# A change to a kernel

A Trainium2 kernel in Tile. Each change is traced through the code before it is run; then its result is given, and at the end why.

## The inputs

From the reference program:

~~~python
D_MODEL = 1024
BATCH = 1
SEQ = 512
DEPTH = 1
CHUNK = 64
Q_BLOCK = 128
N_HEADS_A = 4
HEAD_DIM_A = 128
D_QK_A = 2 * N_HEADS_A * HEAD_DIM_A
D_V_A = 2 * N_HEADS_A * HEAD_DIM_A
D_CONV = D_MODEL
CONV_WIDTH = 3
N_BUCKETS = 32
MAX_DISTANCE = 128
N_GROUPS = 4
EXPERTS_PER_GROUP = 8
N_EXPERTS = N_GROUPS * EXPERTS_PER_GROUP
TOP_K = 2
D_EXPERT = 512
MOE_BLOCK = 512
LN_EPS = 1e-5
RMS_EPS = 1e-6
DEEPNORM_ALPHA = (2.0 * DEPTH) ** 0.25
DEEPNORM_BETA = (8.0 * DEPTH) ** -0.25
N_IN = 2 * D_QK_A + D_V_A + 3 * D_CONV + 2 * D_MODEL
SPLITS = (D_QK_A, 2 * D_QK_A, 2 * D_QK_A + D_V_A,
          2 * D_QK_A + D_V_A + D_CONV, 2 * D_QK_A + D_V_A + 2 * D_CONV,
          2 * D_QK_A + D_V_A + 3 * D_CONV, 2 * D_QK_A + D_V_A + 3 * D_CONV + D_MODEL)
kernel_name = 'hybrid_diffattn_shortconv_hiermoe_deepnorm'
~~~

The reference program's inputs, by name, type and shape:

~~~text
x: float32 [1, 512, 1024]
ln_in_g: float32 [1024]
ln_in_b: float32 [1024]
w_in: float32 [1, 1024, 8192]
b_gate: float32 [1, 2, 1024]
lambda_q: float32 [1, 2, 128]
lambda_k: float32 [1, 2, 128]
subln_g: float32 [1, 256]
rel_bias: float32 [32, 4]
conv_w: float32 [1, 3, 1, 1024]
w_a_proj: float32 [1, 1024, 1024]
w_b_proj: float32 [1, 1024, 1024]
w_o: float32 [1, 1024, 1024]
ln1_g: float32 [1, 1024]
ln1_b: float32 [1, 1024]
w_group: float32 [1, 1024, 4]
b_group: float32 [1, 4]
w_sub: float32 [1, 4, 1024, 8]
b_sub: float32 [1, 4, 8]
w_gate_e: float32 [1, 32, 1024, 512]
w_up_e: float32 [1, 32, 1024, 512]
w_down_e: float32 [1, 32, 512, 1024]
ln2_g: float32 [1, 1024]
ln2_b: float32 [1, 1024]
~~~

## The kernel

This version passes the check below. Parts that the changes do not touch are left out, as marked.

~~~python
from contextlib import ExitStack
import numpy as np
import concourse.bass as bass
import concourse.tile as tile
from concourse import mybir
from concourse._compat import with_exitstack
from concourse.masks import make_identity
F32 = mybir.dt.float32
F32R = mybir.dt.float32r
BF = mybir.dt.bfloat16
I32 = mybir.dt.int32
AF = mybir.ActivationFunctionType
OP = mybir.AluOpType
AX = mybir.AxisListType
PE, ACT, DVE = mybir.EngineType.PE, mybir.EngineType.Activation, mybir.EngineType.DVE
PSUM = bass.MemoryType.PSUM
DRAM = bass.MemoryType.DRAM
S, D = 512, 1024
NT = S // 128
KC = D // 128
H = 4
NE, DE = 32, 512
ALPHA = 2.0 ** 0.25
# ... lines 24 to 29 left out
NP = NE // 2
AHEAD = 14
@with_exitstack
def block(ctx: ExitStack, tc, a, out, dump=None, stop=None):
# ... lines 34 to 36 left out
    small = ctx.enter_context(tc.tile_pool(name="small", bufs=1))
    dram = ctx.enter_context(tc.tile_pool(name="dram", bufs=1, space=DRAM))
    mix = ExitStack()
    work = mix.enter_context(tc.tile_pool(name="work", bufs=2))
    def page(name, shape=(128, 2048), dt=F32):
        return pages.tile(list(shape), dt, name=name, tag="pg")
# ... lines 43 to 50 left out
    def rows_of(w):
        return w.rearrange("(k p) c -> p k c", p=128)
    def rsqrt_steps(dst, src, eps, scale, name):
        v = work.tile([128, 1], F32, name=name + "_v")
        i = work.tile([128, 1], I32, name=name + "_i")
        t = work.tile([128, 1], F32, name=name + "_t")
        y = i.bitcast(F32)
        nc.vector.tensor_scalar(v, src, scale, eps, op0=OP.mult, op1=OP.add)
        yield
        nc.vector.tensor_scalar(i, v.bitcast(I32), -0.5, float(0x5F3759DF), op0=OP.mult, op1=OP.add)
        yield
        for three in (3.0, 12.0):
            nc.vector.scalar_tensor_tensor(t, y, v, y, op0=OP.mult, op1=OP.mult)
            yield
            nc.vector.scalar_tensor_tensor(y, t, -three, y, op0=OP.add, op1=OP.mult)
            yield
        nc.vector.scalar_tensor_tensor(t, y, v, y, op0=OP.mult, op1=OP.mult)
        yield
        nc.vector.tensor_scalar(t, t, -1.0 / 8192, 768.0 / 8192, op0=OP.mult, op1=OP.add)
        yield
        nc.vector.tensor_mul(dst, y, t)
        yield
    def together(*gens, until=None):
        gens = list(gens)
        while gens and (until is None or until in gens):
            gens = [g for g in gens if next(g, "end") != "end"]
        return gens
    HALF = (slice(0, 512), slice(512, 1024))
    def norm_stats(t):
        st = work.tile([128, 4, 6], F32, name="ln_st")
        for i in range(2):
            nc.vector.bn_stats(st[:, i], t[:, HALF[i]])
        return st[:, 0:2]
    def norm_steps(st):
        mv = work.tile([128, 2], F32, name="ln_mv")
        rs = work.tile([128, 1], F32, name="ln_rs")
        nc.vector.bn_aggr(mv, st)
        yield mv, rs
        yield from rsqrt_steps(rs, mv[:, 1:2], 1e-5, 1.0, "ln")
# ... lines 90 to 93 left out
    def layer_norm(t, g, b, st, lead, *others):
        steps = norm_steps(st)
        mv, rs = next(steps)
        for _ in range(lead):
# ... lines 98 to 105 left out
    early = mix.enter_context(tc.tile_pool(name="early", bufs=1))
# ... lines 107 to 118 left out
    ident = small.tile([128, 128], F32, name="ident")
# ... lines 120 to 122 left out
    class Unit:
        def __init__(self, src, name):
            self.src, self.name = src, name
        def load(self):
            self.raw = page("raw_" + self.name, (128, KC, 256))
            nc.sync.dma_start(self.raw, self.src)
        def split(self, eng=nc.vector, first=nc.vector):
# ... lines 130 to 141 left out
    wa, wb, wo = rows_of(a["w_a_proj"][0]), rows_of(a["w_b_proj"][0]), rows_of(a["w_o"][0])
# ... lines 143 to 161 left out
    def one_expert(ev, kind, n, t=None):
        if kind == "d":
            t = page(f"over{kind}{n}", (128, 2, D)) if t is None else t
            src = a["w_down_e"][0].rearrange("e (j p) c -> e p j c", p=128)[bass.ds(ev, 1), :, 2 * n:2 * n + 2]
        else:
            t = page(f"over{kind}{n}", (128, 4, DE)) if t is None else t
            src = a[{"g": "w_gate_e", "u": "w_up_e"}[kind]][0].rearrange("e (p k) f -> e p k f", k=KC)
            src = src[bass.ds(ev, 1), :, 4 * n:4 * n + 4]
        nc.sync.dma_start(t, src)
        return t
    class Experts:
        sequence = [*range(2, NP), 0, 1]
        def __init__(self):
            self.free, self.next, self.tiles = 0, 0, {}
            two = "(h g s) (p k) f -> s h p g k f"
            self.g, self.u = (a[n][0].rearrange(two, h=2, g=2, k=KC) for n in ("w_gate_e", "w_up_e"))
# ... lines 178 to 184 stand in the diff
            while self.free and self.next < len(self.order):
# ... lines 186 to 200 stand in the diff
    ps_mm = mix.enter_context(tc.tile_pool(name="ps_mm", bufs=3, space=PSUM))
    ps_lg = mix.enter_context(tc.tile_pool(name="ps_lg", bufs=2, space=PSUM))
    ps_tp = mix.enter_context(tc.tile_pool(name="ps_tp", bufs=2, space=PSUM))
    ps_pv = mix.enter_context(tc.tile_pool(name="ps_pv", bufs=1, space=PSUM))
    for j in range(3):
        units[j].load()
        nc.sync.dma_start(u(j + 1), x_rows[j + 1])
    state["load"] = 3
    UTH = [page(f"uth{i}", (128, 4, S), F32R) for i in range(2)]
    UTL = [page(f"utl{i}", (128, 4, S), F32R) for i in range(2)]
    uth = lambda k: UTH[k // 4][:, k % 4, :]
    utl = lambda k: UTL[k // 4][:, k % 4, :]
    def transpose_split(src, dst_h, dst_l, tt):
        for i in range(2):
            ps = ps_tp.tile([128, 512], F32, name="tp")
            for k in range(4):
                nc.tensor.transpose(ps[:, k * 128:(k + 1) * 128],
                                    src[:, (i * 4 + k) * 128:(i * 4 + k + 1) * 128], ident)
# ... lines 219 to 223 left out
    def tok_group(unit, lh, ll, tt, dst):
        ps = ps_mm.tile([128, 512], F32, name="mm")
        o = ps[:, 0:256]
        sl = slice(tt * 128, (tt + 1) * 128)
# ... lines 228 to 235 left out
    def normalize_apart(t, mv, rs, g, b):
        nb = work.tile([128, 1], F32, name="ln_nb")
# ... lines 238 to 245 left out
    def input_steps(tt):
        steps = norm_steps(norm_stats(u(tt)))
# ... lines 248 to 330 left out
    ps = ps_tp.tile([128, 512], F32, name="tp")
# ... lines 332 to 335 left out
    ps = ps_tp.tile([128, 512], F32, name="tp")
    nc.tensor.matmul(ps[:, 0:1], ones[0:1, :], lam2[:, 3:4])
    nc.vector.tensor_copy(nlam, ps[:, 0:1])
    ps = ps_tp.tile([128, 512], F32, name="tp")
# ... lines 340 to 346 left out
    def attention(h, qb):
# ... lines 348 to 370 left out
        ps = ps_tp.tile([128, 512], F32, name="tp")
# ... lines 372 to 387 left out
        ps = ps_tp.tile([128, 512], F32, name="tp")
        sl = slice(qb * 128, (qb + 1) * 128)
# ... lines 390 to 416 left out
    def col_group(unit, c, xh, xl, dst):
        ps = ps_mm.tile([128, 512], F32, name="mm")
        sl = slice(c * 128, (c + 1) * 128)
# ... lines 420 to 426 left out
    for tt in range(NT):
# ... lines 428 to 432 left out
    for tt in range(NT):
# ... lines 434 to 439 left out
        for kind in range(2):
# ... lines 441 to 476 left out
    iota1 = small.tile([128, 128], F32, name="iota1")
    nc.gpsimd.iota(iota1, pattern=[[1, 128]], base=1, channel_multiplier=0,
                   allow_small_or_imprecise_dtypes=True)
    desc = small.tile([128, NE], F32, name="desc")
# ... lines 481 to 487 stand in the diff
    row1 = small.tile([128, 1], F32, name="row1")
    nc.gpsimd.iota(row1, pattern=[[0, 1]], base=1, channel_multiplier=1,
                   allow_small_or_imprecise_dtypes=True)
    pairs = small.tile([NP, NP], BF, name="pairs")
    nc.gpsimd.tensor_copy(pairs, ident[0:NP, 0:NP])
    expert_no = small.tile([128, NE], F32, name="expert_no")
    nc.gpsimd.iota(expert_no, pattern=[[1, 8], [8, 4]], base=0, channel_multiplier=0,
                   allow_small_or_imprecise_dtypes=True)
    def router_weights():
        byk = lambda ps: ps[:, 0:288].rearrange("p (k c) -> p c k", c=36)
        t = att.tile([128, KC, 36], F32, name="wb", tag="p", bufs=3)
        nc.gpsimd.tensor_tensor(t, wr, pcol[:, 50:58].unsqueeze(2).to_broadcast([128, KC, 36]), op=OP.mult)
        nc.gpsimd.tensor_tensor(wr, wr, pcol[:, 42:50].unsqueeze(2).to_broadcast([128, KC, 36]), op=OP.mult)
        for w, to in ((t, None), (wr, wsum)):
            ps = ps_tp.tile([128, 512], F32, name="tp")
            nc.tensor.matmul(ps[:, 0:288], ones, w.rearrange("p k c -> p (k c)"))
            if to is None:
# ... lines 505 to 509 left out
    iota2 = early.tile([128, 64], F32, name="iota2")
    for i in range(2):
        nc.gpsimd.tensor_copy(iota2[:, 32 * i:32 * i + 32], iota1[:, 32 - 32 * i:64 - 32 * i])
    XH, XL = [], []
    part = lambda t, tt: t[tt // 2][:, tt % 2, :]
    RK = small.tile([128, NT, NE], F32, name="rk")
    G = small.tile([128, NT, NE], F32, name="g")
# ... lines 517 to 523 stand in the diff
    czh, czl = Late("czh", F32R).at, Late("czl", F32R).at
    for j in range(4):
        T = page(f"conv{j}", (128, 4, S))
        def after_cc(c, o):
            nc.scalar.copy(T[:, c], o)
        def after_ch(c, o):
# ... lines 530 to 533 left out
            nc.scalar.activation(y, z, AF.Identity, scale=tap(2))
            nc.vector.scalar_tensor_tensor(y[:, 1:], z[:, :S - 1], tap(1), y[:, 1:],
                                           op0=OP.mult, op1=OP.add)
            nc.vector.scalar_tensor_tensor(y[:, 2:], z[:, :S - 2], tap(0), y[:, 2:],
                                           op0=OP.mult, op1=OP.add)
# ... lines 539 to 561 left out
    gb_1 = page("gb_1", (128, 2, D))
# ... lines 563 to 584 left out
            stats[tt] = work.tile([128, 4, 6], F32, name="ln_st")
# ... lines 586 to 589 left out
    rows, gates, norms = {}, {}, {}
    def turn_x(tt, j):
        if j == 0:
            rows[tt] = att.tile([128, KC, 128], F32, name="xt", tag="p", bufs=3)
        ps = ps_tp.tile([128, 512], F32, name="tp")
        for k in range(2):
            nc.tensor.transpose(ps[:, k * 128:(k + 1) * 128],
                                u(tt)[:, (j * 2 + k) * 128:(j * 2 + k + 1) * 128], ident)
        nc.scalar.copy(rows[tt][:, 2 * j:2 * j + 2], ps[:, 0:256].rearrange("p (k t) -> p k t", k=2))
    def logits(tt, j):
        if j == 0:
            rows[tt, "logits"] = ps_pv.tile([128, 256], F32, name="pv")
        for k in range(2 * j, 2 * j + 2):
            nc.tensor.matmul(rows[tt, "logits"][:, 0:36], rows[tt][:, k, :], wr[:, k, :],
                             start=(k == 0), stop=(k == KC - 1))
    def norm_x(tt):
        steps = norm_steps(stats[tt])
        mv, rs = next(steps)
        yield
        yield from steps
        nb = work.tile([128, 1], F32, name="ln_nb")
# ... lines 611 to 618 stand in the diff
            XL.append(page(f"xl{tt}", (128, 2, D), F32R))
        xk = u(tt).rearrange("t (p k) -> t k p", k=KC)
        h, l = (part(t, tt).rearrange("t (k p) -> t k p", k=KC) for t in (XH, XL))
        nc.scalar.copy(h, xk)
# ... lines 623 to 629 left out
    def gate_steps(tt):
        L = work.tile([128, 36], F32, name="L", bufs=1)
        rs, nb = norms[tt]
        nc.vector.scalar_tensor_tensor(L, wsum, nb, rbias, op0=OP.mult, op1=OP.add)
        yield
        nc.vector.scalar_tensor_tensor(L, rows[tt, "logits"][:, 0:36], rs, L, op0=OP.mult, op1=OP.add)
        yield
        w = work.tile([128, 16], F32, name="rw")
# ... lines 638 to 648 left out
        nc.scalar.activation(t4, L[:, 0:4], AF.Exp, bias=col(1), accum_out=col(2))
# ... lines 650 to 654 left out
        nc.vector.tensor_add(grouped(ms), grouped(L[:, 4:36]), no.unsqueeze(2).to_broadcast([128, 4, 8]))
        yield
        for i in range(2):
# ... lines 658 to 663 left out
            nc.vector.tensor_scalar(oh[i], desc, col(6 + i), None, op0=OP.is_equal)
            yield
            if i == 0:
                nc.vector.scalar_tensor_tensor(ms, oh[0], 3 * NEG, ms, op0=OP.mult, op1=OP.add)
# ... lines 668 to 681 stand in the diff
        big = mw.tile([128, NT, 384], F32R, name="S", bufs=1).bitcast(F32)
        ta, tb, tc_, td = (big[:, :, i * NP:(i + 1) * NP] for i in range(4))
        nc.gpsimd.tensor_scalar(ta, A, 32.5, -64.0, op0=OP.is_gt, op1=OP.mult)
        nc.gpsimd.tensor_scalar(ta, ta, 32.0, None, op0=OP.add)
# ... lines 686 to 689 left out
        nc.vector.scalar_tensor_tensor(tc_, tc_, 64.0, B, op0=OP.add, op1=OP.add)
        nc.vector.scalar_tensor_tensor(tc_, B, 0.5, tc_, op0=OP.is_gt, op1=OP.mult)
        nc.vector.tensor_tensor(td, B, CAP[:, 1::2].unsqueeze(1).to_broadcast([128, NT, NP]), op=OP.is_le)
        nc.vector.tensor_mul(ta, ta, tb)
# ... lines 694 to 700 stand in the diff
        nc.gpsimd.memset(CAP[:, 0::2], 64.0)
        nc.vector.tensor_scalar(CAP[:, 1::2], CNT[:, 0::2], 32.5, 32.0, op0=OP.is_lt, op1=OP.mult)
        nc.vector.tensor_scalar(CAP[:, 1::2], CAP[:, 1::2], 64.0, None, op0=OP.add)
        nc.gpsimd.memset(CAP[:, 2 * first:2 * first + 4], 64.0)
        nc.vector.tensor_scalar(SEL, CNT[0:1, 0::2], 32.5, None, op0=OP.is_lt)
    def ratio(tt):
        w, _ = gates[tt]
        nc.scalar.activation(w[:, 9:10], w[:, 8:9], AF.Exp)
    def weight_steps(tt):
        w, oh = gates.pop(tt)
        col = lambda i: w[:, i:i + 1]
        g = experts.view(G[:, tt, :])
        nc.vector.scalar_tensor_tensor(col(10), col(9), 1.0, col(2), op0=OP.add, op1=OP.mult)
# ... lines 714 to 725 left out
    last = NT - 1
    first = experts.sequence[0]
# ... lines 728 to 730 left out
    def first_slots(tt):
        r = RK[:, tt, 2 * first:2 * first + 4].rearrange("p (i j) -> p i j", j=2)
        for j, ranks in enumerate((iota2, iota1[:, 0:64])):
            nc.vector.tensor_tensor(S0[:, tt, :, 64 * j:64 * j + 64], ranks.unsqueeze(1).to_broadcast([128, 2, 64]),
                                    r[:, :, j:j + 1].to_broadcast([128, 2, 64]), op=OP.is_equal)
    def dispatch_first():
        banks = [(ps_lg if i < 2 else ps_mm).tile([128, 512], F32, name="lg" if i < 2 else "mm")
                 for i in range(4)]
        for t in banks:
            nc.tensor.matmul(t, onesb, tri[:, 0:1].to_broadcast([128, 512]), start=True, stop=False)
        return banks
    def add_tile(banks, tt):
        r = S0[:, tt].rearrange("p i s -> p (i s)")
        for x in (XH, XL):
            for k in range(KC):
                o = banks[k // 2][:, (k % 2) * 256:(k % 2) * 256 + 256]
                end = tt == last and x is XL and k % 2 == 1
                nc.tensor.matmul(o, part(x, tt)[:, k * 128:(k + 1) * 128], r, start=False, stop=end)
                if end:
                    for i in (k - 1, k):
                        scale_shift(XG[:, i], banks[k // 2][:, (i % 2) * 256:(i % 2) * 256 + 256], i, i % 2)
    def scale_shift(dst, src, k, vector=False):
        g, b = xcol[:, 0, k:k + 1], xcol[:, 1, k:k + 1]
        if vector:
            nc.vector.tensor_scalar(dst, src, g, b, op0=OP.mult, op1=OP.add)
        else:
# ... lines 757 to 796 stand in the diff
    together(gate_steps(last))
    rank(last)
# ... lines 799 to 804 stand in the diff
    nc.gpsimd.tensor_add(GP, of_pair(G)[:, :, :, 0], of_pair(G)[:, :, :, 1])
    if dump:
        dump("rk", RK.rearrange("p t e -> p (t e)"), 0)
        dump("g", G.rearrange("p t e -> p (t e)"), 0)
    mix.close()
    work = ctx.enter_context(tc.tile_pool(name="late", bufs=2))
    mw = ctx.enter_context(tc.tile_pool(name="mw", bufs=2))
    ps_y = ctx.enter_context(tc.tile_pool(name="ps_y", bufs=1, space=PSUM))
    ps_x = ctx.enter_context(tc.tile_pool(name="ps_x", bufs=4, space=PSUM))
    ps_gu = ctx.enter_context(tc.tile_pool(name="ps_gu", bufs=1, space=PSUM))
    GU = [ps_gu.tile([128, DE], F32, name=f"gu{i}") for i in range(2)]
    Y = [ps_y.tile([128, 512], F32, name=f"y{i}") for i in range(2)]
    bank = lambda: ps_x.tile([128, 512], F32, name="x")
    disp = {first // 2: XG}
    weight = {first + i: W0[:, 3 * i:3 * i + 1] for i in range(2)}
    def dispatch(j):
        SO = mw.tile([128, NT, 384], F32R, name="S", bufs=1)
        S_ = SO[:, :, 0:256].rearrange("p t (i s) -> p t i s", i=2)
        for tt in range(NT):
            slots(S_[:, tt], j, tt)
        XG = page(f"xg{j}", (128, KC, 256))
# ... lines 826 to 831 stand in the diff
        for k in range(KC):
            if k % 2 == 0 or more:
                ps = bank()
            c = 0 if more else k % 2 * 256
            o = ps[:, c:c + (320 if more else 256)]
            sl = slice(k * 128, (k + 1) * 128)
            for tt in range(NT):
                r = SO[:, tt, 0:320 if more else 256]
                nc.tensor.matmul(o, part(XH, tt)[:, sl], r, start=(tt == 0), stop=False)
                nc.tensor.matmul(o, part(XL, tt)[:, sl], r, start=False, stop=(tt == NT - 1))
            if more:
                scale_shift(XG[:, k], o[:, 0:256], k)
                scale_shift(over["x"][:, k], o[:, 256:320], k)
            elif k % 2:
# ... lines 846 to 849 left out
        ps = bank()
        for i in range(2):
            for tt in range(NT):
                nc.tensor.matmul(ps[:, 2 * i:2 * i + 2], S_[:, tt, i].bitcast(F32), GP[:, tt, 2 * j:2 * j + 2],
                                 start=(tt == 0), stop=(tt == NT - 1))
        w = mw.tile([128, 4], F32, name="w")
        nc.scalar.copy(w, ps[:, 0:4])
# ... lines 857 to 863 stand in the diff
                              skip_runtime_bounds_check_because="a comparison's result")
    def of_rows(t, sel, p):
        if sel is None:
            return t[:, p // 2]
        t = t[:, bass.ds(sel, 1)] if p == 0 else t[:, p // 2:p // 2 + 1]
        return t.rearrange("p o c -> p (o c)")
    def up(i, sel):
        base = i % 2 * 128
        for k in range(KC):
            for t, kind in zip(GU, "gu"):
                w = experts.tiles[i, kind, k // 2][:, :, k % 2]
                for p in range(4):
                    nc.tensor.matmul(t[32 * p:32 * p + 32], disp[i // 2][:, k, base + 32 * p:base + 32 * p + 32],
                                     of_rows(w, sel, p), start=(k == 0), stop=(k == KC - 1))
            if k % 2:
                experts.load(2)
            yield
    def act(gate, up_, w):
        n = gate.shape[1]
        h = mw.tile([128, n], F32, name=f"h{n}", bufs=1)
        nc.scalar.activation(h, gate, AF.Silu)
        nc.vector.scalar_tensor_tensor(h, h, w, up_, op0=OP.mult, op1=OP.mult)
        return h
    def turn(h):
        ps = bank()
        n = h.shape[1]
        for f in range(n // 128):
            nc.tensor.transpose(ps[:, f * 128:(f + 1) * 128], h[:, f * 128:(f + 1) * 128], ident)
        ht = mw.tile([128, 4, 128], F32, name="ht")
        nc.scalar.copy(ht[:, 0:n // 128], ps[:, 0:n].rearrange("p (f s) -> p f s", s=128))
        return ht
    def down(i, sel, ht):
        for f in range(4):
            for hf in range(2):
                w = experts.tiles[i, "d", f][:, :, HALF[hf]]
                for p in range(4):
                    nc.tensor.matmul(Y[hf][32 * p:32 * p + 32], ht[:, f, 32 * p:32 * p + 32],
                                     of_rows(w, sel, p), start=(f == 0), stop=(f == 3))
        experts.load(4)
    def parts_y(ys):
        YS = mw.tile([128, 2, D], F32R, name="ys", bufs=1)
        for c, y in zip(HALF, ys):
            nc.scalar.copy(YS[:, 0, c], y)
# ... lines 907 to 924 stand in the diff
    def advance(gen, n=99):
        for _ in range(n):
            if gen is None or next(gen, "end") == "end":
                return
    over = {}
    NCH = small.tile([128, NE], F32, name="nch")
    START = small.tile([128, NE], F32, name="start")
    NPASS = small.tile([1, 1], I32, name="npass")
# ... lines 933 to 938 stand in the diff
        both = mw.tile([128, 2, NE], F32, name="over", tag="sm", bufs=1)
        t, o = both[:, 0], both[:, 1]
        nc.gpsimd.tensor_sub(o, CNT, CAP)
        nc.gpsimd.tensor_scalar(NCH, o, 0.5, None, op0=OP.is_gt)
# ... lines 943 to 946 left out
        for n in (1, 2, 4, 8, 16):
            nc.gpsimd.tensor_copy(t, o)
            nc.gpsimd.tensor_add(o[:, n:], t[:, n:], t[:, :NE - n])
        nc.gpsimd.tensor_sub(START, o, NCH)
        nc.gpsimd.tensor_copy(NPASS, o[0:1, NE - 1:NE])
        nc.gpsimd.memset(PASS, 0.0)
        nc.gpsimd.tensor_scalar(HALF_ROWS[:, 1:2], row1, 64.5, None, op0=OP.is_gt)
        nc.gpsimd.tensor_scalar(HALF_ROWS[:, 0:1], row1, 64.5, None, op0=OP.is_lt)
    def next_pass():
        sm = mw.tile([128, 4, NE], F32, name="sm", bufs=1)
# ... lines 957 to 962 left out
        nc.vector.tensor_scalar(PASS, PASS, 1.0, None, op0=OP.add)
# ... lines 964 to 969 left out
        each = ind.unsqueeze(1).to_broadcast([128, NT, NE])
        nc.vector.tensor_sub(big, RK, CAP.unsqueeze(1).to_broadcast([128, NT, NE]))
        nc.vector.tensor_tensor(big, big, each, op=OP.mult)
        nc.vector.reduce_sum(PLACE[:, 0], big, axis=AX.X)
        nc.vector.tensor_scalar(PLACE[:, 0], PLACE[:, 0], col(1), None, op0=OP.subtract)
        nc.vector.tensor_tensor(big, experts_g, each, op=OP.mult)
        nc.vector.reduce_sum(PLACE[:, 1], big, axis=AX.X)
    def expert_of_pass(**kw):
        return nc.values_load(NO[0:1, 0:1], min_val=0, max_val=NE - 1, **kw)
    def one_hot(dst):
        for tt in range(NT):
# ... lines 981 to 1000 stand in the diff
            for t, kind in zip(gu, "gu"):
                for p in range(4):
                    nc.tensor.matmul(t[32 * p:32 * p + 32], x[:, k, p % 2 * 32:p % 2 * 32 + 32],
                                     w[kind, k // 4][:, k % 4, p // 2 * 256:p // 2 * 256 + 256],
                                     start=(k == 0), stop=(k == KC - 1))
        return gu
    def down_over(ht, w):
        y = bank()
        for f in range(4):
            for p in range(4):
                nc.tensor.matmul(y[32 * p:32 * p + 32], ht[:, f % 2, f // 2 * 64 + p % 2 * 32:f // 2 * 64 + p % 2 * 32 + 32],
                                 w["d", f // 2][:, f % 2, HALF[p // 2]], start=(f == 0), stop=(f == 3))
        return y
# ... lines 1014 to 1028 stand in the diff
            sl = slice(k * 128, (k + 1) * 128)
            for tt in range(NT):
                nc.tensor.matmul(o, part(XH, tt)[:, sl], SO[:, tt, 0:64], start=(tt == 0), stop=False)
# ... lines 1032 to 1052 stand in the diff
    for tt in range(NT):
        nc.tensor.transpose(POS_T[0:NP, tt * 128:(tt + 1) * 128], POS[:, tt], ident)
    nc.scalar.copy(POST, POS_T[0:NP])
    ps = bank()
    for i in range(2):
        for tt in range(NT):
            nc.tensor.matmul(ps[:, 2 * i:2 * i + 2], S0[:, tt, i].bitcast(F32), GP[:, tt, first:first + 2],
                             start=(tt == 0), stop=(tt == last))
    nc.scalar.copy(W0, ps[:, 0:4])
    adding = None
    for n, i in enumerate(experts.sequence):
        after = experts.sequence[n + 1] if n + 1 < NP else None
# ... lines 1065 to 1193 stand in the diff
    nf = np.maximum(n, 1).astype(np.float32)
    large = 8 + (np.log(nf / np.float32(8)) / np.float32(np.log(16.0)) * np.float32(8)).astype(np.int32)
    large = np.minimum(large, 15)
    b = np.where(rel > 0, 16, 0) + np.where(n < 8, n, large)
    return (b[None, :] == np.arange(32)[:, None]).astype(np.float32)
def kernel(**inputs):
    import concourse.bacc as bacc
    from concourse.bass_utils import run_bass_kernel_spmd
# ... lines 1202 to 1204 left out
    a = {n: nc.dram_tensor("in_" + n, v.shape, mybir.dt.from_np(v.dtype), kind="ExternalInput").ap()
         for n, v in arrays.items()}
    out = nc.dram_tensor("out", (1, S, D), F32, kind="ExternalOutput").ap()
# ... lines 1208 to 1211 left out
~~~

## The check

Each version is built for the chip and then run in the instruction-level simulator with its race detector on. The run must end, and the outputs must be finite and agree with the reference within bounds. A version can fail by a data race, a semaphore race, a deadlock, NaN or inf, wrong values, a read of memory that it has not written, or a refusal by the build. The simulator fills memory that was never written with NaN and refuses most reads of bytes that still belong to an earlier tile. Tile gives a tile its slot at its first write; tiles of one tag take their slots in the order in which the code first writes them, while other ready work may be reordered; a deadlock over slots is found when the kernel is built.

## Change 1, to the kernel above

~~~diff
--- before.py
+++ after.py
@@ -178,7 +178,7 @@
             self.d = a["w_down_e"][0].rearrange("(h g s) (j p) c -> s h p j g c", h=2, g=2, p=128)
             self.order = [(i, kind, n) for i in self.sequence
                           for kind, n in [(c, n) for n in range(4) for c in "gu"] + [("d", n) for n in range(4)]]
-            self.order[-4:] = [("over", c, n) for n in range(2) for c in "gu"] + self.order[-4:] + \
+            self.order[-16:-12] = [("over", c, n) for n in range(2) for c in "gu"] + self.order[-16:-12] + \
                 [("over", "d", n) for n in range(2)]
         def load(self, more=0):
             self.free += more
@@ -186,15 +186,15 @@
                 i, kind, n = self.order[self.next]
                 if i == "over":
                     t = one_expert(self.over, kind, n)
-                elif kind == "d":
-                    t = page(f"w{kind}{i}_{n}", (128, 2, D))
-                    nc.sync.dma_start(t, self.d[i // 2, i % 2][:, n])
                 else:
-                    t = page(f"w{kind}{i}_{n}", (128, 2, 2, DE))
-                    nc.sync.dma_start(t, getattr(self, kind)[i // 2, i % 2][:, :, 2 * n:2 * n + 2])
+                    t = page(f"w{kind}{i}_{n}", (128, 2, D) if kind == "d" else (128, 2, 2, DE))
+                    self.fill(t, i, kind, n)
                 self.tiles[i, kind, n] = t
                 self.next += 1
                 self.free -= 1
+        def fill(self, t, i, kind, n):
+            src = getattr(self, kind)[i // 2, i % 2]
+            nc.sync.dma_start(t, src[:, n] if kind == "d" else src[:, :, 2 * n:2 * n + 2])
         view = staticmethod(lambda ap: ap.rearrange("p (s g) -> p g s", g=4))
     experts = Experts()
     att = mix.enter_context(tc.tile_pool(name="att", bufs=2))
@@ -481,7 +481,7 @@
     nc.gpsimd.iota(desc, pattern=[[-1, NE]], base=NE, channel_multiplier=0,
                    allow_small_or_imprecise_dtypes=True)
     tri = early.tile([128, 128], BF, name="tri")
-    onesb = small.tile([128, 128], BF, name="onesb")
+    onesb = early.tile([128, 128], BF, name="onesb")
     nc.gpsimd.memset(onesb, 1.0)
     nc.gpsimd.affine_select(out=tri, in_=onesb, pattern=[[1, 128]], compare_op=OP.is_gt, fill=0.0,
                             base=0, channel_multiplier=-1)
@@ -517,7 +517,7 @@
     GP = small.tile([128, NT, NP], F32, name="gp")
     POS = small.tile([128, NT, NP], F32, name="pos")
     POST = small.tile([NP, S], BF, name="post")
-    MEM = small.tile([128, NT, NE], BF, name="mem")
+    MEM = early.tile([128, NT, NE], BF, name="mem")
     CNT = small.tile([128, NE], F32, name="cnt")
     CAP = small.tile([128, NE], F32, name="cap")
     SEL = small.tile([1, NP], I32, name="sel")
@@ -611,8 +611,9 @@
         nc.vector.scalar_tensor_tensor(nb, mv[:, 0:1], -1.0, rs, op0=OP.mult, op1=OP.mult)
         norms[tt] = rs, nb
         yield
+    def normalize_x(tt):
+        rs, nb = norms[tt]
         nc.scalar.activation(u(tt), u(tt), AF.Identity, scale=rs, bias=nb)
-        yield
     def parts_x(tt):
         if tt % 2 == 0:
             XH.append(page(f"xh{tt}", (128, 2, D), F32R))
@@ -668,14 +669,17 @@
                 yield
         nc.vector.tensor_add(MEM[:, tt, :], oh[0], oh[1])
         nc.vector.tensor_sub(col(8), col(5), col(4))
-    def rank(tt):
+    def rank_steps(tt):
         mem = MEM[:, tt, :]
         rk = ps_tp.tile([128, 512], F32, name="tp")
         for i in range(tt):
             nc.tensor.matmul(rk[:, 0:NE], onesb, MEM[:, i, :], start=(i == 0), stop=False)
         nc.tensor.matmul(rk[:, 0:NE], tri, mem, start=(tt == 0), stop=True)
+        yield
         nc.vector.scalar_tensor_tensor(experts.view(RK[:, tt, :]), grouped(rk[:, 0:NE]), 1.0, grouped(mem),
                                        op0=OP.add, op1=OP.mult)
+    def rank(tt):
+        together(rank_steps(tt))
     of_pair = lambda ap: ap.rearrange("p t (i j) -> p t i j", j=2)
     def positions():
         A, B = of_pair(RK)[:, :, :, 0], of_pair(RK)[:, :, :, 1]
@@ -694,7 +698,7 @@
         nc.vector.tensor_mul(tc_, tc_, td)
         nc.vector.tensor_add(POS, ta, tc_)
     def counts():
-        ct = bank()
+        ct = ps_tp.tile([128, 512], F32, name="tp")
         for i in range(NT):
             nc.tensor.matmul(ct[:, 0:NE], onesb, MEM[:, i, :], start=(i == 0), stop=(i == NT - 1))
         nc.vector.tensor_copy(experts.view(CNT), grouped(ct[:, 0:NE]))
@@ -757,40 +761,48 @@
             nc.scalar.activation(dst, src, AF.Identity, scale=g, bias=b)
     prep(NU, NU - 2, nc.gpsimd)
     experts.load(EARLY)
-    nc.gpsimd.tensor_scalar(gb_1, gb_1, ALPHA, None, op0=OP.mult)
     for tt in range(NT):
         for j in range(4):
             if tt == 0 and j < 2:
                 prep(NU, NU - 1 + j, nc.gpsimd)
             o_group(j, tt)
-            before = 4 * tt + j - 1
-            if before >= 0 and before < 4 * last + 3:
+            if tt == 1 and j == 0:
+                nc.gpsimd.tensor_scalar(gb_1, gb_1, ALPHA, None, op0=OP.mult)
+            before = 4 * tt + j - 2
+            if before >= 0:
                 turn_x(before // 4, before % 4)
                 if before > 0:
                     logits((before - 1) // 4, (before - 1) % 4)
             if tt and j == 0:
                 together(norm_x(tt - 1))
-            if tt and j == 1:
+            if tt and j == 2:
                 cast = parts_x(tt - 1)
                 next(cast)
                 together(gate_steps(tt - 1))
                 ratio(tt - 1)
                 together(cast)
-            if tt > 1 and j == 1:
+            if tt and j == 1:
+                normalize_x(tt - 1)
+            if tt > 1 and j == 3:
                 rank(tt - 2)
                 together(weight_steps(tt - 2))
                 first_slots(tt - 2)
     ui += 4
     experts.load(AHEAD - EARLY - 1)
+    turn_x(last, 2)
+    logits(last, 1)
+    turn_x(last, 3)
+    rank_of = rank_steps(last - 1)
+    next(rank_of)
     banks = dispatch_first()
-    turn_x(last, 3)
-    add_tile(banks, 0)
     logits(last, 2)
     logits(last, 3)
+    add_tile(banks, 0)
     together(norm_x(last))
+    normalize_x(last)
+    together(rank_of)
+    first_slots(last - 1)
     add_tile(banks, 1)
-    rank(last - 1)
-    first_slots(last - 1)
     add_tile(banks, last - 1)
     cast = parts_x(last)
     next(cast)
@@ -799,6 +811,7 @@
     first_slots(last)
     together(cast)
     add_tile(banks, last)
+    counts()
     ratio(last)
     together(weight_steps(last - 1))
     together(weight_steps(last))
@@ -826,6 +839,7 @@
         disp[j] = XG
         more = 2 * j == experts.sequence[-2]
         if more:
+            nc.vector.tensor_copy(PLACE, FIRST)
             one_hot(SO[:, :, 256:384])
             over["x"] = mw.tile([128, KC, 64], F32, name="xo", bufs=1)
         yield
@@ -857,7 +871,8 @@
         for i in range(2):
             weight[2 * j + i] = w[:, 3 * i:3 * i + 1]
         if more:
-            rows_over(SO[:, :, 256:384])
+            over["st"] = page("over_st", (128, 4, S), F32R)
+            over["w"] = rows_over(SO[:, :, 256:384], over["st"])
         yield
     def select(i):
         return nc.values_load(SEL[0:1, i:i + 1], engines=(PE,), min_val=0, max_val=1,
@@ -907,18 +922,23 @@
         for c, y in zip(HALF, ys):
             nc.vector.tensor_sub(YS[:, 1, c], y, YS[:, 0, c].bitcast(F32))
         return YS
-    def rows_of(i):
+    def rows_of(i, st=None):
         ps = bank()
         nc.tensor.matmul(ps, pairs[:, i:i + 1].to_broadcast([NP, 128]), POST)
-        st = mw.tile([128, S], F32R, name="st", bufs=1)
+        if st is None:
+            st = mw.tile([128, S], F32R, name="st", bufs=1)
         nc.vector.tensor_scalar(st, ps, row1, None, op0=OP.is_equal)
         return st
-    def combine(st, YS):
+    def combine(st, YS, more=None):
         for tt in range(NT):
-            for c in HALF:
+            sl = slice(tt * 128, (tt + 1) * 128)
+            for hf, c in enumerate(HALF):
                 ps = bank()
-                for n in range(2):
-                    nc.tensor.matmul(ps, st[:, tt * 128:(tt + 1) * 128], YS[:, n, c], start=(n == 0), stop=(n == 1))
+                terms = [(st[:, sl], YS[:, n, c]) for n in range(2)]
+                if more is not None:
+                    terms += [(more[:, hf, sl], more[:, 2 + n]) for n in range(2)]
+                for n, (l, r) in enumerate(terms):
+                    nc.tensor.matmul(ps, l, r, start=(n == 0), stop=(n == len(terms) - 1))
                 o = u(tt)[:, c]
                 nc.vector.tensor_add(o, o, ps)
                 yield
@@ -933,6 +953,7 @@
     NO = small.tile([1, 1], I32, name="no")
     PASS = small.tile([128, 1], F32, name="pass")
     PLACE = small.tile([128, 2, NT], F32, name="place")
+    FIRST = small.tile([128, 2, NT], F32, name="first")
     HALF_ROWS = small.tile([128, 2], F32, name="half_rows")
     experts_g = G
     def count_over():
@@ -981,20 +1002,20 @@
             nc.vector.tensor_scalar(dst[:, tt].rearrange("p (c s) -> p c s", c=2),
                                     iota1[:, 0:64].unsqueeze(1).to_broadcast([128, 2, 64]),
                                     PLACE[:, 0, tt:tt + 1], None, op0=OP.is_equal)
-    def rows_over(so):
+    def rows_over(so, st):
         twice = [so[:, tt].bitcast(F32) for tt in range(NT)]
         ps = bank()
         for tt in range(NT):
             nc.tensor.matmul(ps[:, 0:2], twice[tt], PLACE[:, 1, tt:tt + 1].to_broadcast([128, 2]),
                              start=(tt == 0), stop=(tt == NT - 1))
-        over["w"] = mw.tile([128, 2], F32, name="wo")
-        nc.scalar.copy(over["w"], ps[:, 0:2])
+        weights = mw.tile([128, 2], F32, name="wo")
+        nc.scalar.copy(weights, ps[:, 0:2])
         ps = bank()
         for tt in range(NT):
             nc.tensor.matmul(ps[:, tt * 128:(tt + 1) * 128], twice[tt], ident)
-        over["st"] = page("over_st", (128, 4, S), F32R)
         for c in range(2):
-            nc.vector.tensor_scalar(over["st"][:, c], ps, HALF_ROWS[:, c:c + 1], None, op0=OP.mult)
+            nc.vector.tensor_scalar(st[:, c], ps, HALF_ROWS[:, c:c + 1], None, op0=OP.mult)
+        return weights
     def up_over(x, w):
         gu = [bank()[:, 0:256] for _ in range(2)]
         for k in range(KC):
@@ -1014,15 +1035,14 @@
     def parts_over(YO, y):
         nc.scalar.copy(YO[:, 0], y)
         nc.vector.tensor_sub(YO[:, 1], y, YO[:, 0].bitcast(F32))
-    def other_pass(w):
+    def other_pass(w, st, x):
         next_pass()
         ev = expert_of_pass()
         for c, n in w:
             one_expert(ev, c, n, w[c, n])
         SO = mw.tile([128, NT, 384], F32R, name="S", bufs=1)
         one_hot(SO[:, :, 0:128])
-        rows_over(SO[:, :, 0:128])
-        x = page("over_x", (128, KC, 64))
+        weights = rows_over(SO[:, :, 0:128], st)
         ps = bank()
         for k in range(KC):
             o = ps[:, k * 64:(k + 1) * 64]
@@ -1032,21 +1052,28 @@
                 nc.tensor.matmul(o, part(XL, tt)[:, sl], SO[:, tt, 0:64], start=False, stop=(tt == NT - 1))
         for k in range(KC):
             scale_shift(x[:, k], ps[:, k * 64:(k + 1) * 64], k)
-        ht = turn(act(*up_over(x, w), over["w"][:, 0:1]))
-        YO = over["st"][:, 2:4]
-        parts_over(YO, down_over(ht, w))
+        ht = turn(act(*up_over(x, w), weights[:, 0:1]))
+        nc.scalar.copy(st[:, 2], down_over(ht, w))
         for tt in range(NT):
             for i, c in enumerate(HALF):
                 ps = bank()
-                for n in range(2):
-                    nc.tensor.matmul(ps, over["st"][:, i, tt * 128:(tt + 1) * 128], YO[:, n],
-                                     start=(n == 0), stop=(n == 1))
+                nc.tensor.matmul(ps, st[:, i, tt * 128:(tt + 1) * 128], st[:, 2])
                 nc.vector.tensor_add(u(tt)[:, c], u(tt)[:, c], ps)
+    def other_passes():
+        w = {(c, n): page(f"other{c}{n}", (128, 4, DE)) for n in range(2) for c in "gu"}
+        w |= {("d", n): page(f"otherd{n}", (128, 2, D)) for n in range(2)}
+        st = page("other_st", (128, 4, S))
+        x = page("other_x", (128, KC, 64))
+        with tc.For_i(1, npass):
+            other_pass(w, st, x)
+    POS_T = bank()
+    for tt in range(NT):
+        nc.tensor.transpose(POS_T[0:NP, tt * 128:(tt + 1) * 128], POS[:, tt], ident)
+    nc.scalar.copy(POST, POS_T[0:NP])
     coming = None
     sels = {first: None, first + 1: None}
     steps = up(first, None)
     advance(steps, 2)
-    counts()
     positions()
     advance(steps, 3)
     POS_T = bank()
@@ -1065,129 +1092,146 @@
         if n % 2 == 0 and n + 2 < NP:
             coming = dispatch(experts.sequence[n + 2] // 2)
             advance(coming, 1)
-        if after is not None and after not in sels:
-            sels[after] = select(after)
-        advance(steps)
-        h = act(*GU, weight[i])
         if n == 0:
             for tt in range(NT):
                 residual_x(tt)
             experts.load(1)
+        if after is not None and after not in sels:
+            sels[after] = select(after)
+        if n == NP - 2:
+            npass = nc.values_load(NPASS[0:1, 0:1], min_val=0, max_val=16)
+        advance(steps)
+        h = act(*GU, weight[i])
+        if n == 0:
             count_over()
         if n == 2:
             next_pass()
+            nc.vector.tensor_copy(FIRST, PLACE)
             experts.over = expert_of_pass(engines=(mybir.EngineType.SP,),
                                           skip_runtime_bounds_check_because="the number of an expert")
         if n:
             st = rows_of(before)
-            adding = combine(st, YS)
+            adding = combine(st, YS, over["st"] if n == NP - 1 else None)
         if n == NP - 1:
             gb_2 = page("gb_2", (128, 2, D))
             nc.sync.dma_start(gb_2[:, 0], a["ln2_g"].to_broadcast([128, D]))
             nc.sync.dma_start(gb_2[:, 1], a["ln2_b"].to_broadcast([128, D]))
+            last_rows = rows_of(i, page("last_rows", (128, S), F32R))
         for _ in range(2):
             advance(coming, 1)
             advance(adding, 3)
-        if n < NP - 1:
-            ht = turn(h)
+        if n == NP - 2:
+            over_w = {(c, m): experts.tiles["over", c, m] for m in range(2) for c in "gud"}
+            gu = up_over(over["x"], over_w)
+            experts.load(4)
+            h2 = act(*gu, over["w"][:, 0:1])
+        ht = turn(h)
         advance(adding, 2)
-        before = i
         if n % 2:
             advance(coming)
-        if n < NP - 1:
-            down(i, sels[i], ht)
+        before = i
+        down(i, sels[i], ht)
         if n == NP - 2:
-            npass = nc.values_load(NPASS[0:1, 0:1], min_val=0, max_val=16)
-            tc.mark_branch_hint_location("other passes", hint=(npass > 1), engines=[PE])
+            parts_over(over["st"][:, 2:4], down_over(turn(h2), over_w))
+            experts.load(2)
         if n < NP - 1:
             YS = parts_y(Y)
             steps = up(after, sels[after])
-    last_rows = rows_of(i)
-    YO = over["st"][:, 2:4]
-    nc.gpsimd.memset(YO.bitcast(F32), 0.0)
-    over_w = {(c, n): experts.tiles["over", c, n] for n in range(2) for c in "gud"}
-    over_st = over["st"]
-    with tc.If(npass > 0) as some:
-        gu = up_over(over["x"], over_w)
-        ht = turn(h)
-        h2 = act(*gu, over["w"][:, 0:1])
-        down(i, sels[i], ht)
-        y = down_over(turn(h2), over_w)
-        parts_over(YO, y)
-        with tc.If(npass > 1, label="other passes"):
-            with tc.For_i(1, npass):
-                other_pass(over_w)
-    with some.Else():
-        down(i, sels[i], turn(h))
-    YS = parts_y(Y)
-    last_rows = rows_of(i)
-    last_banks = [*GU, *(bank() for _ in range(4)), *Y]
+    O = [page(f"o{i}", (128, 2, D)) for i in range(2)]
+    o = lambda tt: O[tt // 2][:, tt % 2, :]
+    means = work.tile([128, NT, 2], F32, name="means", bufs=1)
+    for tt in range(NT):
+        nc.vector.bn_aggr(means[:, tt], norm_stats(u(tt)))
     banks = {}
-    mv = work.tile([128, NT, 2], F32, name="mv2", bufs=1)
+    def residual(tt):
+        banks[tt] = GU if tt == 0 else [bank() for _ in HALF]
+        for c, ps in zip(HALF, banks[tt]):
+            nc.tensor.matmul(ps, ident, u(tt)[:, c], start=True, stop=False)
+    residual(0)
+    row_mean = work.tile([128, 2], F32, name="row_mean", bufs=1)
+    st = work.tile([128, 4, 6], F32, name="ln_st")
+    YS = mw.tile([128, 2, D], F32R, name="ys", bufs=1)
+    for i, c in enumerate(HALF):
+        nc.scalar.copy(YS[:, 0, c], Y[i])
+        nc.vector.bn_stats(st[:, i], Y[i])
+    nc.vector.bn_aggr(row_mean, st[:, 0:2])
+    for i, c in enumerate(HALF):
+        nc.vector.tensor_sub(YS[:, 1, c], Y[i], YS[:, 0, c].bitcast(F32))
+    mu = work.tile([128, 2, NT], F32, name="mu", bufs=1)
+    ps = bank()
+    for tt in range(NT):
+        nc.tensor.matmul(ps[:, 2 * tt:2 * tt + 2], last_rows[:, tt * 128:(tt + 1) * 128].bitcast(F32),
+                         row_mean[:, 0:1].to_broadcast([128, 2]))
+    nc.vector.tensor_add(mu[:, 0], ps[:, 0:2 * NT].rearrange("p (t i) -> p t i", i=2)[:, :, 0], means[:, :, 0])
+    nc.vector.tensor_scalar(mu[:, 1], mu[:, 0], -1.0, None, op0=OP.mult)
+    sq = work.tile([128, NT, 2], F32, name="sq", bufs=1)
     rs = work.tile([128, NT], F32, name="rs2", bufs=1)
-    nb = work.tile([128, NT], F32, name="nb2", bufs=1)
+    scratch = page("squares", (128, 2, D))
     def sums(tt):
-        banks[tt] = last_banks[2 * tt:2 * tt + 2]
-        for h, ps in zip(HALF, banks[tt]):
-            nc.tensor.matmul(ps, ident, u(tt)[:, h], start=True, stop=False)
-        st = work.tile([128, 2, 6], F32, name="st2", bufs=3)
-        yield
+        if tt:
+            residual(tt)
         for hf, ps in enumerate(banks[tt]):
             for i in range(2):
-                nc.tensor.matmul(ps, over_st[:, hf, tt * 128:(tt + 1) * 128], YO[:, i], start=False, stop=False)
                 nc.tensor.matmul(ps, last_rows[:, tt * 128:(tt + 1) * 128], YS[:, i, HALF[hf]],
                                  start=False, stop=(i == 1))
-            nc.vector.bn_stats(st[:, hf], ps)
-            yield
-        nc.vector.bn_aggr(mv[:, tt], st)
-        yield
-    def halves_on_vector(tt):
-        return HALF if tt == NT - 1 else HALF[1:]
-    def centre(tt):
-        for h in halves_on_vector(tt):
-            nc.vector.scalar_tensor_tensor(u(tt)[:, h], banks[tt][h.start // 512], mv[:, tt, 0:1], gb_2[:, 0, h],
+            nc.scalar.activation(scratch[:, tt % 2, HALF[hf]], ps, AF.Square, bias=mu[:, 1, tt:tt + 1],
+                                 accum_out=sq[:, tt, hf:hf + 1])
+            nc.vector.scalar_tensor_tensor(o(tt)[:, HALF[hf]], ps, mu[:, 0, tt:tt + 1], gb_2[:, 0, HALF[hf]],
                                            op0=OP.subtract, op1=OP.mult)
             yield
-    def send(tt, h, eng=nc.sync):
-        eng.dma_start(out[0, tt * 128:(tt + 1) * 128, h], u(tt)[:, h])
+    def deviation(tt):
+        v, y, t = (work.tile([128, 2], dt, name=f"two{i}") for i, dt in enumerate((F32, I32, F32)))
+        c, yf = rs[:, tt:tt + 2], y.bitcast(F32)
+        nc.vector.tensor_add(v, sq[:, tt:tt + 2, 0], sq[:, tt:tt + 2, 1])
+        yield
+        nc.vector.tensor_scalar(v, v, 1.0 / D, 1e-5, op0=OP.mult, op1=OP.add)
+        yield
+        nc.vector.tensor_scalar(y, v.bitcast(I32), -0.5, float(0x5F3759DF), op0=OP.mult, op1=OP.add)
+        yield
+        for three in (3.0, 12.0, 0.0):
+            nc.vector.tensor_mul(t, yf, yf)
+            yield
+            nc.vector.tensor_mul(t, t, v)
+            yield
+            if three:
+                nc.vector.scalar_tensor_tensor(yf, t, -three, yf, op0=OP.add, op1=OP.mult)
+                yield
+        nc.vector.tensor_scalar(t, t, -1.0 / 8192, 768.0 / 8192, op0=OP.mult, op1=OP.add)
+        yield
+        nc.vector.tensor_mul(c, yf, t)
+        yield
+    def send(tt, c):
+        (nc.sync if c.start else nc.scalar).dma_start(out[0, tt * 128:(tt + 1) * 128, c], o(tt)[:, c])
     def scale(tt):
-        r = rs[:, tt:tt + 1]
-        if len(halves_on_vector(tt)) < 2:
-            x, h = u(tt)[:, HALF[0]], HALF[0]
-            nc.scalar.activation(x, banks[tt][0], AF.Identity, scale=r, bias=nb[:, tt:tt + 1])
-            nc.gpsimd.tensor_mul(x, x, gb_2[:, 0, h])
-            if tt < NT - 2:
-                nc.gpsimd.tensor_add(x, x, gb_2[:, 1, h])
-                send(tt, h)
-        for h in halves_on_vector(tt):
-            x = u(tt)[:, h]
-            nc.vector.scalar_tensor_tensor(x, x, r, gb_2[:, 1, h], op0=OP.mult, op1=OP.add)
-            send(tt, h, nc.scalar)
-            yield
-        if tt == NT - 2:
-            yield
-            x, h = u(tt)[:, HALF[0]], HALF[0]
-            nc.vector.tensor_add(x, x, gb_2[:, 1, h])
-            send(tt, h)
-    def deviation(tt):
-        c = slice(tt, tt + 1)
-        yield from rsqrt_steps(rs[:, c], mv[:, tt, 1:2], 1e-5, 1.0, "ln2")
-        nc.vector.scalar_tensor_tensor(nb[:, c], mv[:, tt, 0:1], -1.0, rs[:, c], op0=OP.mult, op1=OP.mult)
-        yield
-    def both(*gens):
-        for _ in range(4):
-            for g in gens:
-                next(g)
-        return gens
+        for c in HALF:
+            x = o(tt)[:, c]
+            nc.vector.scalar_tensor_tensor(x, x, rs[:, tt:tt + 1], gb_2[:, 1, c], op0=OP.mult, op1=OP.add)
+            send(tt, c)
+            yield
     together(sums(0))
-    together(sums(1), centre(0))
-    sum2, sum3 = sums(2), sums(3)
+    together(sums(1))
+    first = deviation(0)
+    sum2 = sums(2)
     next(sum2)
-    first = both(deviation(0), deviation(1))
-    together(*first, sum2, centre(1))
-    together(sum3)
-    together(deviation(2), deviation(3), scale(0), scale(1), centre(2), centre(3))
-    together(scale(2), scale(3))
+    together(first, sum2)
+    scaling = scale(0)
+    next(scaling)
+    together(sums(3), scaling)
+    together(deviation(2), scale(1))
+    for tt in (2, 3):
+        together(scale(tt))
+    with tc.If(npass > 1):
+        together(combine(last_rows, YS))
+        other_passes()
+        for tt in range(NT):
+            steps = norm_steps(norm_stats(u(tt)))
+            mv, r = next(steps)
+            together(steps)
+            for c in HALF:
+                x = o(tt)[:, c]
+                nc.vector.scalar_tensor_tensor(x, u(tt)[:, c], mv[:, 0:1], gb_2[:, 0, c], op0=OP.subtract, op1=OP.mult)
+                nc.vector.scalar_tensor_tensor(x, x, r, gb_2[:, 1, c], op0=OP.mult, op1=OP.add)
+                send(tt, c)
 def t5_onehot():
     rel = np.arange(NDIFF, dtype=np.int32) - (S - 1)
     n = np.abs(rel)
~~~

### Trace

1. Hunks in order.
   - `order[-4:]` becomes `order[-16:-12]`, which moves the "over" loads. `fill` refactors the DMA.
   - `onesb` and `MEM` move from pool `small` to pool `early`.
   - `norm_x` loses its activation, which becomes `normalize_x`.
   - `rank` is split into `rank_steps`.
   - `counts` takes its bank from `ps_tp`, tag "tp", instead of `bank()`.
   - The token loop's lags change, and so does the tail order.
   - `counts()` moves ahead of `ratio(last)`.
   - `FIRST` is added; `PLACE` is restored from it.
   - `rows_of`, `combine` and `rows_over` gain arguments.
   - `other_pass` takes its own pages.
   - A block `POS_T = bank()`, four transposes of `POS`, and a copy to `POST` is added before `coming = None`.
   - The expert loop now runs the last expert's `down` and the over pass inline.
   - The final norm is rewritten with `means`, `mu`, `sq`, `O` and `scratch`, and a `tc.If(npass > 1)` block.

2. Load order. Each expert has 12 entries: 8 of g/u, then 4 of d. `sequence` ends in 0, 1, so the last 12 entries are expert 1's, and `[-16:-12]` is expert 0's four "d" entries. The new order is four over g/u, four "d" of expert 0, two over "d", then expert 1. Is `self.over` set before the first such load? It is set at n == 2 through `expert_of_pass`, and these entries come near n == 13 or 14 with a lookahead of about 14 pages. That is much later, so this closes. `fill` yields the same sources as the removed lines: `src[:, n]` for d and `src[:, :, 2 * n:2 * n + 2]` for g/u.

3. Pool `early` is entered on `mix`, so `onesb` and `MEM` end at `mix.close()`. Which uses lie later? The printed matmuls that read them are in `rank_steps`, `dispatch_first` (`nc.tensor.matmul(t, onesb, ...)`) and `counts`. The first two run before `dump`. `counts()` now runs right after `add_tile(banks, last)`, also before `mix.close()`. Its bank is `ps_tp`, which is still open. `CNT`, `CAP` and `SEL` are in `small`. `MEM[:, 3]` comes from `gate_steps(last)`, which is traced earlier. This closes.

4. Token loop. `before = 4*tt + j - 2`: at tt=0, j=2 it is 0, giving turn_x(0,0); at tt=3, j=3 it is 13, giving turn_x(3,1) and logits(3,0). The tail does turn_x(last,2), logits(last,1), turn_x(last,3), logits(last,2), logits(last,3). All four pairs of each row tile are covered.

   For tile 0, turn_x(0,3) is at before=3, i.e. tt=1, j=1. `normalize_x(0)` is traced after it in the same trip, so the transposes read the unnormalised `u(0)`. logits(0,3) is at before=4, i.e. tt=1, j=2, where `gate_steps(0)` follows it. `norms[0]` is set at tt=1, j=0, before `normalize_x`. `parts_x` at j=2 follows the activation at j=1. In the tail, `turn_x(last,3)` also precedes `normalize_x(last)`.

   `rank_of` holds a "tp" tile across `next`: the later users are none until `rank(last)`, after `together(rank_of)`, because `dispatch_first` uses `ps_lg` and `ps_mm` and `logits` only the existing "pv" tile. No slot cycle appears there.

5. The new `POS_T` block: who writes `POS` before it? The added lines are
   `POS_T = bank()`, `nc.tensor.transpose(POS_T[0:NP, tt * 128:(tt + 1) * 128], POS[:, tt], ident)` and `nc.scalar.copy(POST, POS_T[0:NP])`, standing directly ahead of `coming = None`. The printed writer of `POS` is the last line of `positions`: `nc.vector.tensor_add(POS, ta, tc_)`. Its call is `positions()`, after `steps = up(first, None)` and `advance(steps, 2)`, that is, below the new block. `POS = small.tile([128, NT, NP], F32, name="pos")` only names the tile.

   Could the original block have been moved, with `positions()` also moved? The hunk's context keeps `positions()`, `advance(steps, 3)` and a second `POS_T = bank()` after it, and the kernel text shows the second four transposes and copy following. So the block is duplicated and the early copy has no producer.

   Trip tt=0 reads `POS[:, 0]`, shape [128, 16], 64 bytes on each of 128 partitions. Dependencies follow program order, so the later `tensor_add` is a write after this read and no wait makes the read come second. The read meets bytes of a tile that has had no first write, on every schedule. Whether the pool has handed it a slot by then is the builder's affair; in either case the access is to unwritten memory.

6. Could unseen lines supply a write to `POS`? Lines 728 to 730 and 686 to 689 are left out. The second range is inside `positions`, so it is not run earlier. The first stands at `first = experts.sequence[0]`, where the `S0`, `XG` and `W0` names would be expected. Nothing printed initialises `POS`, and the transposition after `positions()` is the one that needs its values.

7. Over pass and combination, briefly. `over["st"]` columns 0 and 1 are written by `rows_over` during `dispatch` when `more` holds, columns 2 and 3 by `parts_over` at n == NP-2, and `combine(st, YS, over["st"])` reads all four at n == NP-1. Writers come first. `PLACE` is restored from `FIRST`, written at n == 2 after `next_pass()`, before `one_hot` near n == 12.

8. Final norm, briefly. `residual(0)` uses `GU`, whose readers in `act` are traced before. `means` is over 1024 columns of `u`, `row_mean` over `Y`; the mean of the sum is linear, so `mu` matches. `sq` sums squares of `ps - mu`, scaled by 1/D. `deviation(0)` covers columns 0 and 1 after sums 0 and 1; `deviation(2)` follows sums 2 and 3. `ps_x` has four slots: sums 1 and 2 take four, and sums 3 reuses those of 1 after its readers. No fault shows there.

9. Weighing: steps 2 to 4, 7 and 8 close on the printed lines. Step 5 is certain on every schedule and early: the PE transposes `POS` before the only printed call that fills it. The forecast is a read of never-written memory, with a refusal at build time or NaN as lesser possibilities for how the same read is reported.

Verdict before the run: it reads memory that it has not written, or goes out of bounds (chance of passing: 4 in 100).

### Result

The version produced NaN or inf.

~~~text
NonfiniteError: x_4777 has 8192 nan elements, 100%
~~~

## Trying a fix

Step 5 found it. The 8192 NaN elements fit `POS` (128 × 4 × 16) or its transpose (16 × 512); the `x` of `x_4777` is the name that `bank()` gives its tiles, and `POS_T`, the transpose, is one of them. The repair must let `positions()` precede every transpose of `POS`; the later block already does, so the early copy goes.

~~~diff
--- before.py
+++ after.py
@@ -1067,8 +1067,4 @@
         with tc.For_i(1, npass):
             other_pass(w, st, x)
-    POS_T = bank()
-    for tt in range(NT):
-        nc.tensor.transpose(POS_T[0:NP, tt * 128:(tt + 1) * 128], POS[:, tt], ident)
-    nc.scalar.copy(POST, POS_T[0:NP])
     coming = None
     sels = {first: None, first + 1: None}
~~~

With the early block gone, `POS` is first read after `positions()` has written all of it, and `POST` is written once, before `rows_of` reads it. The patch adds no tile and takes one use off the four slots of `bank()`. The remaining risk is a second fault hidden so far in the inline over pass, the reordered expert loads or the rewritten final norm, none of which the failing run need have reached. Passing is likely. Chance of passing: 88 in 100.

The patched version passed the check.

The run confirms that deleting the early block removes the NaN and that the patched version passes the simulator's check; it was not run on a chip. The patch cures the fault, because every printed transpose of `POS` now follows `positions()`. It gives up only a duplicate: the later block remains. The other hunks passed together, so none of them is proven alone.

## Why change 1 failed

The check's text decides the case: memory that was never written holds NaN, and naming a tile in a pool writes nothing. Before the change, the only printed transposes of `POS` stood after `positions()`, and that place protected them. A chip would likely not be harmed: the later block recomputes all of `POST` before `rows_of`, its only printed reader, runs in the expert loop.

The trace in hindsight. Step 5 decided the case and holds. Step 9 and the verdict misranked the outcome: they put a read of never-written memory first and NaN among the lesser possibilities, but the build accepted the read and the NaN fill was caught as a `NonfiniteError`. Step 6 weighed two left-out ranges only, though more are left out; the failing run and the pass of the patched version agree with its conclusion.

To carry over. When a diff adds or moves a read of a tile, check that writes of all the bytes it reads come above it in program order; a later write, or a second copy of the block in the right place, does not cover the early read.
